# A change to a kernel

A Trainium2 kernel in raw Bass. Each change is traced through the code before it is run; then its result is given, and at the end why.

## The inputs

From the reference program:

~~~python
D_MODEL = 2048
BATCH = 1
SEQ = 256
DEPTH = 2
DEC_BATCH = 8
DEC_SEQ = 1
PAST_LEN = 2048
PAGE_SIZE = 128
N_A_LAYERS = DEPTH // 2
N_B_LAYERS = DEPTH - N_A_LAYERS
RMS_EPS = 1e-6
D_POOL = D_MODEL
POOL_WINDOWS = (2, 4, 8, 16)
N_POOL_GROUPS = len(POOL_WINDOWS)
POOL_GROUP_DIM = D_POOL // N_POOL_GROUPS
POOL_STATE = max(POOL_WINDOWS) - 1
HEAD_DIM = 128
DIL_PATTERNS = ((128, 1), (512, 4), (2048, 16))
N_DIL_GROUPS = len(DIL_PATTERNS)
HEADS_PER_GROUP = D_MODEL // 256
N_KV_HEADS = HEADS_PER_GROUP // 2
KV_DIM = N_KV_HEADS * HEAD_DIM
DIL_BLOCK = 128
MAX_WINDOW = max(w for w, _ in DIL_PATTERNS)
N_MEM = 256
MEM_HEADS = 4
MEM_HEAD_DIM = 128
MEM_DIM = MEM_HEADS * MEM_HEAD_DIM
D_FF = -(-8 * D_MODEL // (3 * 256)) * 256
kernel_name = 'yoco_pool_dilated_mem_decoder_step'
~~~

The reference program's inputs, by name, type and shape:

~~~text
x_prompt: float32 [1, 256, 2048]
x_sample: float32 [8, 1, 2048]
mem_prompt: float32 [1, 256, 2048]
state_pool: float32 [1, 8, 15, 2048]
cache_win_k: float32 [8, 2048, 4, 128]
cache_win_v: float32 [8, 2048, 4, 128]
cache_mem_k: float32 [2, 8, 256, 4, 128]
cache_mem_v: float32 [2, 8, 256, 4, 128]
norm_mix: float32 [2, 2048]
norm_mem_q: float32 [2, 2048]
norm_mem_kv: float32 [2, 2048]
norm_ffn: float32 [2, 2048]
pool_w_in: float32 [1, 2048, 2048]
pool_w_group: float32 [1, 4, 512, 512]
pool_scale: float32 [1, 2048]
pool_w_out: float32 [1, 2048, 2048]
norm_kv: float32 [2048]
w_k_shared: float32 [2048, 512]
w_v_shared: float32 [2048, 512]
dil_w_q: float32 [1, 2048, 3072]
dil_w_o: float32 [1, 1024, 2048]
mem_w_q: float32 [2, 2048, 512]
mem_w_k: float32 [2, 2048, 512]
mem_w_v: float32 [2, 2048, 512]
mem_w_o: float32 [2, 512, 2048]
ffn_w_gate: float32 [2, 2048, 5632]
ffn_w_up: float32 [2, 2048, 5632]
ffn_w_down: float32 [2, 5632, 2048]
norm_final: float32 [2048]
~~~

## The kernel

This version passes the check below. Parts that the changes do not touch are left out, as marked.

~~~python
from contextlib import ExitStack
import numpy as np
import concourse.bass as bass
from concourse import mybir
F32 = mybir.dt.float32
F32R = mybir.dt.float32r
ALU = mybir.AluOpType
ACT = mybir.ActivationFunctionType
AX = mybir.AxisListType
P = 128
D = 2048
DC = D // P
TP = 256
TS = 8
T = TP + TS
# ... lines 16 to 19 left out
KVH = 4
NG = 3
# ... lines 22 to 32 left out
GAIN = {"memkv": (0, 16), "mix": (32, 48), "memq": (64, 80), "ffn": (96, 112), "kv": (128,), "final": (144,),
        "scale": (160,)}
PHASES = [
# ... lines 36 to 43 left out
    ("dq", 24, 12), ("dk", 0, 16), ("do", 8, 8),
# ... lines 45 to 48 left out
N0, G0 = {}, {}
# ... lines 50 to 55 left out
TURN0, _t = {}, 0
for _name, _nb, _ni in PHASES:
    if _nb == 0:
        TURN0[_name] = _t
        _t += _ni
CACHED = [(("mem", 0), 7), (("mem", 1), 8), (("x", 0), 11), (("x", 1), 12), (("x", 2), 13), (("state", 0), 14)]
for _l in range(2):
    CACHED += [((f"mk{_l}", i), s) for i, s in enumerate((9, 10, 5, 9))]
    CACHED += [((f"mv{_l}", i), s) for i, s in enumerate((0, 1, 2, 9))]
    if _l == 0:
        CACHED += [(("dk", b), 15 + b) for b in range(TS)]
# ... lines 67 to 83 left out
SQ0 = {"memq0": 0, "ffn0": 1, "kv": 2, "memq1": 3, "ffn1": 4, "final": 5}
STAT = {"mem": 1, "mix0": 2, "memq0": 3, "ffn0": 4, "kv": 5, "memq1": 6, "ffn1": 7, "final": 8}
def trunk(nc, a, o):
    (y_p, y_s, pool_p, pool_s, wk_p, wv_p, k_s, v_s, mem_k_p, mem_v_p) = o
    ctx = ExitStack()
    with ctx:
        def sb(name, shape, dt=F32):
            return ctx.enter_context(nc.sbuf_tensor(name, shape, dt))
        def sem(name):
            return ctx.enter_context(nc.semaphore(name))
# ... lines 94 to 112 left out
        kv_flat = sb("kv_flat", [P, KVH * T + 2 * MEMD])
        KT = kv_flat[:, 0:KVH * T].rearrange("p (h t) -> p h t", h=KVH)
        V = kv_flat[:, KVH * T:KVH * T + 2 * MEMD].rearrange("p (c k) -> p c k", c=2)
        mask = sb("mask", [P, NG, 2 * P])
        ident = sb("ident", [P, P])
        ones = sb("ones", [P, P])
# ... lines 119 to 121 left out
        ssq = sb("ssq", [P, 2, T])
# ... lines 123 to 126 left out
        tmp = sb("tmp", [P, 2360])
        qd = att[:, 0:12 * T].rearrange("p (a g h t) -> p a g h t", a=2, g=NG, h=2)
        qm = att[:, 0:4 * T].rearrange("p (h t) -> p h t", h=NH_MEM)
        def KTb(b):
            home, at = ((att, 0), (kx, 0), (kx, 1548), (att, 1548))[b] if b < 4 else (xs_flat, (b - 4) * 1548)
            return home[:, at:at + 1548].rearrange("p (k j) -> p k j", k=12)
        def shared_rows(kind, b):
            late = (N0["do"] + 2) % NSPLIT, (N0["do"] + 3) % NSPLIT
            if kind == "dk":
# ... lines 136 to 140 left out
            return xs_flat[:, 4 * 1548:4 * 1548 + 1536] if b == 3 else KTb(b - 4).rearrange("p k j -> p (k j)")[:, 0:1536]
# ... lines 142 to 144 left out
        QzD = att[:, 3168:3936].rearrange("p (g b k h) -> p g b k h", g=NG, b=TS, k=KVH)
        QzM = att[:, 3936:4064].rearrange("p (b h c) -> p b h c", b=TS, h=NH_MEM)
        gateF = tmp[:, 0:2 * T].rearrange("p (m t) -> p m t", m=2)
        siluF = tmp[:, 2 * T:4 * T].rearrange("p (m t) -> p m t", m=2)
        upF = tmp[:, 4 * T:6 * T].rearrange("p (m t) -> p m t", m=2)
        UP = TP + 16
        U, Ta, Tb = (tmp[:, i * 2 * UP:(i + 1) * 2 * UP].rearrange("p (m t) -> p m t", m=2) for i in range(3))
        wsum = tmp[:, 6 * UP:6 * UP + 128].rearrange("p (m b) -> p m b", m=DC)
        ut = tmp[:, 6 * UP + 128:6 * UP + 128 + DC * 23].rearrange("p (m t) -> p m t", m=DC)
        usm = tmp[:, 2200:2216].rearrange("p (m b) -> p m b", m=2)
        us2 = tmp[:, 2216:2232].rearrange("p (m b) -> p m b", m=2)
        invc = tmp[:, 2232:2296].rearrange("p (g t) -> p g t", g=4)
        stage = att[:, 0:1024]
        stage2 = att[:, 1024:2048]
        stage_m = tmp[:, 0:1024]
        stage_u = kv_flat[:, 0:1024]
        zF = xs_flat[:, 0:16 * T].rearrange("p (j m t) -> p j m t", j=8, m=2)
        gain_rows = att[:, 2048:2304]
        VT = att[:, 2048:2048 + 4 * T].rearrange("p (h t) -> p h t", h=KVH)
        S = tmp[:, 0:1152]
# ... lines 165 to 171 stand in the diff
        PsDf = tmp[:, 0:774].rearrange("p (b j) -> p b j", b=2)
        PTzD = tmp[:, 776:1544].rearrange("p (g b k h) -> p g b k h", g=NG, b=TS, k=KVH)
        PTzM = tmp[:, 1808:2064].rearrange("p (k b h c) -> p k b h c", k=2, b=TS, h=NH_MEM)
        Os = tmp[:, 1552:1808].rearrange("p (b d) -> p b d", b=2)
        Vrep = tmp[:, 2064:2320].rearrange("p (b d) -> p b d", b=2)
        std = sb("std", [P, T])
        stdc = sb("stdc", [P, 3])
        sq = sb("sq", [P, 2, T])
        Vsm = sq[0:TS, :, :].rearrange("p m t -> p (m t)")[:, 0:MEMD]
        sq_flat = sq[:, :, :].rearrange("p m t -> p (m t)")
        PsM = sq[:, :, 0:TP]
        acc = ctx.enter_context(nc.psum_tensor("acc", [P, 4, 512], F32))
        ab = ctx.enter_context(nc.psum_tensor("ab", [P, 4, 512], F32))
        ident_in, gains_in, mask_in = sem("ident_in"), sem("gains_in"), sem("mask_in")
        raw_in = [[sem(f"raw_in{i}_{half}") for half in range(2)] for i in range(NSPLIT)]
        hi_ready, lo_ready = sem("hi_ready"), sem("lo_ready")
        half_used = sem("half_used")
        turned = sem("turned")
        acc_free = sem("acc_free")
        high_ready, low_ready = sem("high_ready"), sem("low_ready")
        xs_ready = sem("xs_ready")
        xs_high = sem("xs_high")
        h_ready = sem("h_ready")
        stat_ready, std_ready = sem("stat_ready"), sem("std_ready")
        sq_ready, sq_added = sem("sq_ready"), sem("sq_added")
        xhi_ready, rows_summed, diag_ready = sem("xhi_ready"), sem("rows_summed"), sem("diag_ready")
        silu_ready = sem("silu_ready")
        zeros_ready = sem("zeros_ready")
        s_ready, s_free = sem("s_ready"), sem("s_free")
        nb_ready, e_ready, p_ready = sem("nb_ready"), sem("e_ready"), sem("p_ready")
# ... lines 202 to 207 stand in the diff
        cached_in = [sem(f"cached_in{i}") for i in range(31)]
        y_ready = sem("y_ready")
        y_out = [sem("y_out0"), sem("y_out1")]
        rms_ready = sem("rms_ready")
        y_stored = sem("y_stored")
        stored = [sem("stored0"), sem("stored1")]
        out_done = sem("out_done")
        side_turned, side_free = sem("side_turned"), sem("side_free")
        vs_done = sem("vs_done")
        vrep_in = sem("vrep_in")
# ... lines 218 to 229 left out
        def weight_source(n):
# ... lines 231 to 250 left out
            if name == "dq":
                hp, g = divmod(i // 2, NG)
# ... lines 253 to 265 left out
        def cached(key, j=0):
# ... lines 267 to 269 left out
            if key == ("x", 0):
                return tmp[:, 0:BLK]
# ... lines 272 to 280 left out
            if key == ("dk", 0):
                return (mKT[:, 0, 0:2, :], mKT[:, 0, 2:4, :])[j].rearrange("p h t -> p (h t)") if j < 2 else mV[:, 0, 0, :]
            return shared_rows(*key)[:, j * MEMD:(j + 1) * MEMD]
        def load_cached(eng, key):
# ... lines 285 to 302 left out
            else:
                src = a["cache_win_k" if kind == "dk" else "cache_win_v"][i].rearrange("t h d -> t (h d)")
# ... lines 305 to 309 left out
        def landed(eng, n, half, more=0):
# ... lines 311 to 326 left out
        def _(eng):
# ... lines 328 to 349 left out
            def cols(w, k0, nk, c):
# ... lines 351 to 360 left out
            while n < NBLOCKS:
                name = [p for p, nb, _ in PHASES if nb and N0[p] <= n][-1]
                if name in in_loop and n == N0[name]:
# ... lines 364 to 366 left out
                    if name[2] == "g":
                        loop_blocks(name, turns, per, lambda i, j: cols(
                            a["ffn_w_gate" if j < 2 else "ffn_w_up"][l], 8 * (j % 2), 8, i * 256 + f0 * P))
                    else:
                        loop_blocks(name, turns, per, lambda i, j: cols(
# ... lines 372 to 379 left out
            for c in range(3):
                dst, src = (y_p[0, c * P:(c + 1) * P, :], raw[:, c, :]) if c < 2 else (y_s[:, 0, :], att[0:TS, 0:D])
                for k in range(2):
                    eng.wait_ge(y_out[k], c + 1)
                    cols = slice(k * 1024, (k + 1) * 1024)
                    eng.dma_start(dst[:, cols], src[:, cols]).then_inc(y_stored, 16)
            eng.wait_ge(y_stored, 16 * 6)
        @block.scalar
        def _(eng):
# ... lines 389 to 398 left out
            def root(k, width=T, cols=0):
                eng.wait_ge(stat_ready, k)
                if width:
                    last = nc.scalar.activation(std[:, 0:width], ab[:, 3, 0:width], ACT.Sqrt, bias=eps[:, :], scale=1.0 / D)
                if cols:
                    last = nc.scalar.activation(stdc[:, 0:2], ab[:, 3, 300:302], ACT.Sqrt, bias=eps[:, :], scale=1.0 / D)
                if cols == 3:
# ... lines 406 to 414 left out
            def side_copy(k, out):
                eng.wait_ge(side_turned, k + 1)
                rows, width = out.shape
                nc.scalar.copy(out, ab[0:rows, 0:2, :].rearrange("p b c -> p (b c)")[:, 0:width]).then_inc(side_free, 1)
            def copy_item(g, out, in_):
                eng.wait_ge(acc_free, g)
                nc.scalar.copy(out, in_).then_inc(acc_free, 1)
            def gain_column(gen, m):
                return GAIN["kv"][0] + m if gen == "kv" else GAIN[gen[:-1]][int(gen[-1])] + m
            def squares(gen, j, g):
                q = SQ0[gen]
                eng.wait_ge(acc_free, g + 1)
                if j > 1 or j and q:
                    eng.wait_ge(sq_added, 7 * q + j - 1)
                nc.scalar.activation((sq if j else ssq)[:, :, :], x[:, 2 * j:2 * j + 2, :], ACT.Square).then_inc(sq_ready, 1)
            def high_tiles(gen, m0, g=None):
                if g is not None:
                    eng.wait_ge(acc_free, g + 1)
                for m in (m0, m0 + 1):
                    c = gain_column(gen, m)
                    nc.scalar.activation(xs[:, m, 0, :], x[:, m, :], ACT.Copy, scale=gains[:, c:c + 1]).then_inc(xs_high, 1)
                if g is not None:
                    squares(gen, m0 // 2, g)
            def high_items(gen, l):
                upto(N0[f"mo{l}"] + 3)
                for i in range(4):
                    for j in range(2):
                        high_tiles(gen, 4 * i + 2 * j, G0[f"mo{l}"] + 2 * i + j)
# ... lines 443 to 448 left out
            def memory_queries(l):
# ... lines 450 to 453 left out
                root(STAT[f"memq{l}"])
# ... lines 455 to 478 left out
            def ffn(l):
                for part in range(3):
                    n, g, turns = N0[f"f{l}g{part}"], G0[f"f{l}g{part}"], PARTS[part] // 2
                    def turn(i):
                        hi(n + 2, 4 * i)
                        if part == 0 and isinstance(i, int):
                            root(STAT[f"ffn{l}"])
                            nc.scalar.preload_act_table(ACT.Silu)
                        hi(n + 3, 4 * i)
                        eng.wait_ge(acc_free, 2 * i + (g + 1))
# ... lines 489 to 510 left out
            def high_x(gen, m, src, width):
                c = GAIN[gen[:-1]][0 if gen == "memkv0" else int(gen[-1])] + m
                return nc.scalar.activation(xs[:, m, 0, 0:width], src, ACT.Copy, scale=gains[:, c:c + 1]).then_inc(xhi_ready, 1)
# ... lines 514 to 525 left out
            eng.wait_ge(acc_free, G0["xload"] + 1)
# ... lines 527 to 532 left out
            root(STAT["mem"], TP)
# ... lines 534 to 540 left out
            eng.wait_ge(std_ready, STAT["mem"] + 1)
# ... lines 542 to 551 left out
            root(STAT["mix0"])
            upto(N0["grp"] + 1)
            for gi in range(4):
                upto(N0["grp"] + gi + 2)
                for j in range(2):
                    g = G0["grp"] + 2 * gi + j
                    eng.wait_ge(half_used, 2 * (N0["grp"] + gi) + 1 + j)
                    eng.wait_ge(acc_free, g)
# ... lines 560 to 562 left out
                    last.then_inc(acc_free, 1)
# ... lines 564 to 575 left out
            root(STAT["kv"])
# ... lines 577 to 586 left out
            def dil_exp(h):
                c = 2 * (h == NH - 1)
                softmax_exp([(part, part, c + i, 4 + c + i) for i, part in enumerate(scores_of(h))])
            for hp in range(4):
                for j in range(6):
                    upto(N0["dq"] + 6 * hp + j + 2)
                    if hp == 0 and j == 1:
                        side_copy(SIDE["vt"], V.rearrange("p c k -> p (c k)"))
                        side_copy(SIDE["vt"] + 1, Vsm)
                    if hp and j in (0, 2):
                        dil_exp(2 * hp - 2 + j // 2)
            gk = G0["dk"]
# ... lines 599 to 610 stand in the diff
                softmax_exp([(PsDf[:, q, :], ab[:, q, 0:387], 16 + q, 20 + q)])
            dil_keys(0)
            dil_exp(6)
            dil_keys(1)
            dil_exp(7)
            for b in range(2, 6):
                dil_keys(b)
            dil_samples_exp(0)
            for b in range(6, TS):
# ... lines 620 to 628 left out
            for j in range(8):
                upto(N0["f1d2"] + 3 * (j // 2) + 4)
                squares("final", j, G0["f1d2"] + j)
            upto(NBLOCKS - 1)
            nc.scalar.preload_act_table(ACT.Sqrt)
            root(STAT["final"], 0, 3)
            for k in range(1, 6, 2):
                eng.wait_ge(turned, TURN0["y"] + k + 1)
# ... lines 637 to 641 left out
        def _(eng):
            mm = nc.tensor.matmul
# ... lines 644 to 647 left out
            def item_free(g, more=0):
                if g >= 2:
                    eng.wait_ge(acc_free, more + (g - 1))
            def products(out, s, col, tile, first, last):
                hi_, lo_ = tile
                w_hi, w_lo = whi[:, s, col:col + P], wlo[:, s, col:col + P]
                mm(out, w_hi, hi_, start=first, stop=False)
                mm(out, w_hi, lo_, start=False, stop=False)
                return mm(out, w_lo, hi_, start=False, stop=last)
            def xtile(k, width=T):
                return xs[:, k, 0, 0:width], xs[:, k, 1, 0:width]
            def htile(k, width=T):
                h, k = (hA, k) if k < 8 else (hB, k - 8)
                return h[:, k, 0, 0:width], h[:, k, 1, 0:width]
            def xs_wait(gen):
                return lambda k: eng.wait_ge(xs_ready, 16 * GEN[gen] + k + 1)
            def h_wait(base):
                return lambda k: eng.wait_ge(h_ready, base + k // 2 + 1) if k % 2 == 0 else None
            def pair_item(n, g, nb, tile, ready=None, nmore=0, gmore=0, width=T, after_first=None, halves=None):
                item_free(g, gmore)
                for i in range(nb):
                    for k in range(8):
# ... lines 670 to 673 left out
                        for m in range(2):
                            last = products(acc[:, 2 * (g % 2) + m, 0:width], (n + i) % NSPLIT, k * 256 + m * P,
                                            tile(8 * i + k, width), i == k == 0, i == nb - 1 and k == 7)
# ... lines 677 to 682 left out
            def pair_phase(name, items, nb, tile, ready=None, width=T, after_first=None):
                for j in range(items):
                    pair_item(N0[name] + nb * j, G0[name] + j, nb, tile, ready if j == 0 else None, width=width,
# ... lines 686 to 704 left out
            def value_phase(name, samples, tile=None, ready=None, after=None):
# ... lines 706 to 709 left out
                for i in range(4):
                    s = (n + i) % NSPLIT
                    for k in range(4):
# ... lines 713 to 716 left out
                        for c in range(3 if samples else 2):
                            out, t0, tn = (acc[:, 2 * (g % 2) + c, :], c * P, P) if c < 2 else (acc[0:TS, 2 * ((g + 1) % 2), :], TP, TS)
                            x_hi, x_lo = (part[:, t0:t0 + tn] for part in (tile or xtile)(4 * i + k))
                            w_hi, w_lo = whi[:, s, k * 512:(k + 1) * 512], wlo[:, s, k * 512:(k + 1) * 512]
                            mm(out, x_hi, w_hi, start=i == k == 0, stop=False)
                            mm(out, x_hi, w_lo, start=False, stop=False)
                            last = mm(out, x_lo, w_hi, start=False, stop=i == 3 and k == 3)
# ... lines 724 to 734 left out
            def turn_item(g, parts):
                item_free(g)
                for rows, j, n, src in parts:
                    last = nc.tensor.transpose(acc[0:rows, 2 * (g % 2) + j // 4, (j % 4) * P:(j % 4) * P + n],
                                               src, ident[0:src.shape[0], 0:src.shape[0]])
                last.then_inc(turned, 1)
            def row_statistics(k, d, samples):
                eng.wait_ge(diag_ready, d)
                for c in range(2):
                    last = mm(ab[:, 3, c * P:(c + 1) * P], ones[:, :], sq_flat[:, c * P:(c + 1) * P], start=True, stop=True)
# ... lines 745 to 760 stand in the diff
                sc, vo = 2 * (g % 2), 2 * ((g + 1) % 2)
                def scores(h):
                    eng.wait_ge(acc_free, g + h // 2 + 1)
                    if h == 0:
                        eng.wait_ge(kt_free, k0 + 4)
                    if h >= 2:
                        eng.wait_ge(e_ready, E0[f"m{l}"] + h - 1)
                    for q in range(2):
                        last = mm(ab[:, h % 2, q * TP:(q + 1) * TP], qm[:, h, q * P:(q + 1) * P], mKT[:, l, h, :],
# ... lines 770 to 778 left out
                def weigh(h):
# ... lines 780 to 783 left out
                    for k in range(2):
                        last = mm(ab[:, 3, o:o + TP], mV[:, l, k, h * P:(h + 1) * P], PTm[:, k, :], start=k == 0, stop=k == 1)
                    last.then_inc(o_ready, 1)
                def turn_keys(b):
                    key = (f"mk{l}", b // 2)
                    cached_landed(eng, key)
                    if b == 4:
                        eng.wait_ge(acc_free, g + 1)
# ... lines 792 to 800 left out
                def sample_scores(q):
                    eng.wait_ge(qz_ready, l + 1)
                    eng.wait_ge(kt_free, k0 + TS)
                    for h in range(NH_MEM):
                        for b in range(4 * q, 4 * q + 4):
                            r = 32 * (b % 4)
                            last = mm(acc[r:r + NH_MEM, sc + q, 0:TP], QzM[:, b, h, :], KTm(b)[:, h, :],
# ... lines 808 to 815 left out
                def sample_values(q, between=None):
# ... lines 817 to 819 left out
                    for k in range(2):
                        for h in range(NH_MEM):
                            for b in range(4 * q, 4 * q + 4):
                                rows = cached((f"mv{l}", b // 2)).rearrange("p (b k c) -> p b k c", b=2, k=2)
                                r = 32 * (b % 4)
                                last = mm(acc[r:r + NH_MEM, vo + q, 0:P], PTzM[:, k, b, h, :],
# ... lines 826 to 833 left out
                pair_item(n, g, 2, xtile, xs_wait(f"memq{l}"), after_first=lambda: statistics(STAT[f"memq{l}"]),
# ... lines 835 to 856 left out
            def dil_scores(h):
                a_, hh, kv = (h // 2) % 2, h % 2, h // 2
                eng.wait_ge(acc_free, G0["dq"] + 3 * (h // 2) + 3)
# ... lines 860 to 863 left out
                for g in range(NG):
                    mm(ab[:, g // 2, (g % 2) * TP:(g % 2 + 1) * TP], qd[:, a_, g, hh, P:TP], KT[:, kv, 0:TP],
                       start=True, stop=True)
                for g in range(NG):
                    last = mm(ab[:, 2, g * P:(g + 1) * P], qd[:, a_, g, hh, 0:P], KT[:, kv, 0:P], start=True, stop=True)
# ... lines 869 to 876 left out
            def dil_out(h):
                following(eng, pt_ready)
                v = slice((h // 2) * P, (h // 2 + 1) * P)
                mm(ab[:, 3, 0:TP], V[:, 0, v], PT[:, 0:TP], start=True, stop=False)
                mm(ab[:, 3, P:TP], V[:, 1, v], PT[:, TP:TP + P], start=False, stop=True).then_inc(o_ready, 1)
            gk = G0["dk"]
            def dil_turn_keys(b):
                cached_landed(eng, ("dk", b))
                for part in range(2):
                    turn_item(gk + 2 * b + part, [(P, i, P, cached(("dk", b), j // 4)[:, (j % 4) * P:(j % 4 + 1) * P])
# ... lines 887 to 892 stand in the diff
                    for kv in range(KVH):
                        for b in range(4 * q, 4 * q + 4):
                            r = 32 * (b % 4)
                            last = mm(ab[r:r + NH, q, g * 129:(g + 1) * 129], QzD[:, g, b, kv, :], KTb(b)[:, KVH * g + kv, :],
                                      start=g == kv == 0, stop=kv == KVH - 1, skip_group_check=True)
                            if g == NG - 1 and kv == KVH - 1:
                                last.then_inc(scored, 1)
            def dil_turn_samples(q):
                following(eng, p_ready)
                for g in range(NG):
                    last = nc.tensor.transpose(ab[:, 2, g * P:(g + 1) * P], PsD[:, q, g, 0:P], ident[:, :])
                last.then_inc(t_ready, 1)
            def dil_sample_values(q, between=None):
# ... lines 906 to 908 left out
                for g in range(NG):
                    for kv in range(KVH):
                        for b in range(4 * q, 4 * q + 4):
# ... lines 912 to 914 left out
                            last = mm(ab[r:r + NH, (3, 0)[q], 0:P], PTzD[:, g, b, kv, :],
                                      cached(("dv", b), g)[:, kv * P:(kv + 1) * P], start=g == kv == 0,
                                      stop=g == NG - 1 and kv == KVH - 1)
                            if g == NG - 1 and kv == KVH - 1:
# ... lines 919 to 924 left out
            def dil_last():
# ... lines 926 to 931 left out
                dil_turn_keys(3)
                dil_out(6)
                dil_turn_keys(4)
                dil_turn(7)
                dil_sample_scores(0)
                dil_out(7)
                dil_turn_keys(5)
                dil_turn_keys(6)
                dil_turn_samples(0)
# ... lines 941 to 948 stand in the diff
            eng.wait_ge(zeros_ready, 1)
            for c in range(2):
                cached_landed(eng, ("mem", c))
                for j in range(2):
                    turn_item(G0["memload"] + 2 * c + j, [(P, m, P, cached(("mem", c))[:, (8 * j + m) * P:(8 * j + m + 1) * P])
                                                          for m in range(8)])
            eng.wait_ge(gains_in, GAINS_IN)
            turn_item(G0["xload"], [(P, 0, P, gain_rows[:, 0:P]), (P, 1, 48, gain_rows[0:48, P:2 * P])])
            def memory_keys_out(l):
                eng.wait_ge(acc_free, G0[f"memk{l}"] + 2)
                turn_item(G0[f"memkt{l}"], [(P, 4 * c + h, P, mKT[:, l, h, c * P:(c + 1) * P])
                                            for c in range(2) for h in range(NH_MEM)])
            value_phase("memv0", False, None, xs_wait("memkv0"), lambda: row_statistics(STAT["mem"], 1, False))
            for c in range(3):
# ... lines 963 to 967 left out
                else:
# ... lines 969 to 972 left out
                    last.then_inc(turned, 1)
# ... lines 974 to 977 left out
            pair_phase("memk0", 2, 2, xtile, width=TP)
            value_phase("memv1", False, htile, lambda k: eng.wait_ge(low_ready, k + 1))
            memory_keys_out(0)
            pair_phase("memk1", 2, 2, htile, width=TP)
            memory_keys_out(1)
            pair_phase("win", 8, 2, xtile, xs_wait("mix0"), after_first=lambda: row_statistics(STAT["mix0"], 2, True))
# ... lines 984 to 991 left out
            def ffn(l):
                for part in range(3):
                    g_, d_ = f"f{l}g{part}", f"f{l}d{part}"
                    turns = PARTS[part] // 2
                    if part == 0:
                        pair_item(N0[g_], G0[g_], 2, xtile, xs_wait(f"ffn{l}"), after_first=lambda: statistics(STAT[f"ffn{l}"]))
# ... lines 998 to 1016 left out
            pair_phase("ksh", 2, 2, xtile, xs_wait("kv"), after_first=lambda: statistics(STAT["kv"]))
            def turn_shared(k, of, g):
                eng.wait_ge(acc_free, g + 2)
                side_turn(SIDE[k], [(P, 4 * c + h, P, of[:, h, c * P:(c + 1) * P]) for c in range(2) for h in range(KVH)])
            def turn_shared_samples(k, of):
                side_turn(SIDE[k] + 1, [(TS, h, P, of[:, h, TP:T]) for h in range(KVH)])
            keys = {0: lambda: turn_shared("kt", KT, G0["ksh"]), 1: lambda: turn_shared_samples("kt", KT)}
# ... lines 1024 to 1026 left out
            steps = [lambda h: dil_scores(h), lambda h: dil_scores(h + 1), lambda h: dil_turn(h), lambda h: dil_out(h),
                     lambda h: dil_turn(h + 1), lambda h: dil_out(h + 1)]
            for hp in range(4):
                for g in range(NG):
                    n, gi = N0["dq"] + 6 * hp + 2 * g, G0["dq"] + 3 * hp + g
                    first = (lambda hp=hp, g=g: steps[2 * g](2 * hp - 2)) if hp else None
                    pair_item(n, gi, 2, xtile, xs_wait("mix1") if hp == g == 0 else None, after_first=first,
                              halves=values if hp == g == 0 else None)
                    if hp:
                        steps[2 * g + 1](2 * hp - 2)
            dil_last()
            eng.wait_ge(h_ready, hd + NH + 1)
            pair_phase("do", 8, 1, htile)
            mem_layer(1)
# ... lines 1041 to 1049 stand in the diff
                    eng.wait_ge(std_ready, STAT["final"] + 1)
                elif k > 3:
                    eng.wait_ge(y_out[k % 2], 1)
                rows, t0 = (P, c * P) if c < 2 else (TS, TP)
                for m in range(8):
                    last = nc.tensor.transpose((ab if c == 1 else acc)[0:rows, 2 * (g % 2) + m // 4, (m % 4) * P:(m % 4 + 1) * P],
                                               xg[:, 8 * j + m, t0:t0 + rows], ident[:, :])
                last.then_inc(turned, 1)
        @block.vector
        def _(eng):
# ... lines 1060 to 1073 left out
            def banks(g, width=T):
                return acc[:, 2 * (g % 2):2 * (g % 2) + 2, 0:width]
            def columns(g):
                return acc[:, 2 * (g % 2):2 * (g % 2) + 2, :].rearrange("p b (s c) -> p (b s) c", c=P)
            def twice(ap):
                return ap.rearrange("p (o t) -> p o t", o=1).to_broadcast([P, 2, ap.shape[1]])
            def rms(k, width=T, cols=0, signal=None):
                eng.wait_ge(std_ready, k + 1)
                if width:
                    v.reciprocal(R[:, 0:width], std[:, 0:width])
                if cols:
                    v.reciprocal(Rc[:, 0:2], stdc[:, 0:2])
                if cols == 3:
# ... lines 1087 to 1090 left out
            def split_x(gain, m0, width=T):
                def dst(m, part):
                    return xs[:, m, part, 0:width]
                for m in (m0, m0 + 1):
                    v.tensor_scalar(dst(m, 0), x[:, m, 0:width], gains[:, gain + m:gain + m + 1], None, ALU.mult)
                eng.drain()
                for m in (m0, m0 + 1):
                    v.scalar_tensor_tensor(out=dst(m, 1), in0=x[:, m, 0:width], scalar=gains[:, gain + m:gain + m + 1],
                                           in1=dst(m, 0).bitcast(F32), op0=ALU.mult, op1=ALU.subtract).then_inc(xs_ready, 1)
            def low_tiles(gen, m0):
                for m in (m0, m0 + 1):
                    c = GAIN["kv"][0] + m if gen == "kv" else GAIN[gen[:-1]][int(gen[-1])] + m
                    eng.wait_ge(xs_high, XS0[gen] + m + 1)
                    v.scalar_tensor_tensor(out=xs[:, m, 1, :], in0=x[:, m, :], scalar=gains[:, c:c + 1],
                                           in1=xs[:, m, 0, :].bitcast(F32), op0=ALU.mult, op1=ALU.subtract).then_inc(xs_ready, 1)
            def add_x(g, m0):
                dst = x[:, m0:m0 + 2, :]
                v.tensor_tensor(dst, banks(g), dst, ALU.add).then_inc(acc_free, 1)
            def final_tiles(m0):
                eng.drain()
                for m in (m0, m0 + 1):
                    c = GAIN["final"][0] + m
                    last = v.tensor_scalar(xg[:, m, :], x[:, m, :], gains[:, c:c + 1], None, ALU.mult)
                last.then_inc(y_ready, 1)
            def split_h(h, t, src, tn=2):
# ... lines 1116 to 1118 left out
            def stage_item(g, k, rows, width=2 * 512):
                dst = (stage_u, stage2, stage_m, stage_u)[k]
                flat = acc[0:rows, 2 * (g % 2):2 * (g % 2) + 2, :].rearrange("p b c -> p (b c)")
                v.tensor_copy(dst[0:rows, 0:width], flat[:, 0:width]).then_inc(acc_free, 1)
            v.memset(ones[:, :], 1.0)
            v.memset(eps[:, :], EPS)
            v.memset(ab[:, :, :], 0.0).then_inc(zeros_ready, 1)
            for c in range(2):
                for j in range(2):
                    eng.wait_ge(turned, TURN0["memload"] + 2 * c + j + 1)
                    v.tensor_copy(memT[:, 8 * j:8 * j + 8, c * P:(c + 1) * P], columns(G0["memload"] + 2 * c + j)).then_inc(acc_free, 1)
            eng.wait_ge(turned, TURN0["xload"] + 1)
            v.tensor_copy(gains[:, :], acc[:, 2 * (G0["xload"] % 2), 0:176]).then_inc(acc_free, 1)
            eng.drain()
            def low_x(gen, m, src, width):
                c = GAIN[gen[:-1]][0 if gen == "memkv0" else int(gen[-1])] + m
                eng.wait_ge(xhi_ready, 16 * XHI[gen] + m + 1)
                v.scalar_tensor_tensor(out=xs[:, m, 1, 0:width], in0=src, scalar=gains[:, c:c + 1],
                                       in1=xs[:, m, 0, 0:width].bitcast(F32), op0=ALU.mult, op1=ALU.subtract).then_inc(xs_ready, 1)
# ... lines 1138 to 1147 left out
            def memory_keys(l, j):
                block_used(N0[f"memk{l}"] + 2 * j + 1)
                g = G0[f"memk{l}"] + j
                v.tensor_tensor(mKT[:, l, 2 * j:2 * j + 2, :], banks(g, TP), twice(R[:, 0:TP]), ALU.mult).then_inc(acc_free, 1)
            def memory_values(l):
# ... lines 1153 to 1156 left out
                last.then_inc(acc_free, 1)
            def memory_keys_staged(l):
                eng.wait_ge(turned, TURN0[f"memkt{l}"] + 1)
# ... lines 1160 to 1169 left out
            rms(STAT["mem"], TP, 2)
# ... lines 1171 to 1174 left out
            for c in range(3):
                for j in range(2 if c < 2 else 1):
                    g = G0["xt"] + 2 * c + j
                    eng.wait_ge(turned, TURN0["xt"] + 2 * c + j + 1)
                    if c < 2:
                        v.tensor_copy(x[:, 8 * j:8 * j + 8, c * P:(c + 1) * P], columns(g)).then_inc(acc_free, 1)
                    else:
                        v.tensor_copy(x[:, :, TP:T].rearrange("p (h m) b -> p m b h", h=2),
                                      acc[:, 2 * (g % 2), 0:P].rearrange("p (m b h) -> p m b h", b=TS, h=2)).then_inc(acc_free, 1)
                        eng.drain()
            upto(N0["memk0"] + 1)
            for j in range(2):
                g = G0["st"] + j
                eng.wait_ge(turned, TURN0["st"] + j + 1)
                for q in range(2):
                    w = 2 << (2 * j + q)
                    rows = columns(g)[:, 4 * q:4 * q + 4, 0:TS * NST].rearrange("p s (b t) -> p s b t", t=NST)
                    last = v.tensor_reduce(wsum[:, 8 * j + 4 * q:8 * j + 4 * q + 4, :], rows[:, :, :, NST - (w - 1):NST],
                                           AX.X, ALU.add)
                last.then_inc(acc_free, 1)
            upto(N0["memk0"] + 2)
            eng.wait_ge(stat_ready, STAT["mem"])
# ... lines 1197 to 1200 left out
            v.tensor_reduce(ssq[:, 0, 0:TS], squares.rearrange("p m b -> p b m"), AX.X, ALU.add).then_inc(diag_ready, 1)
# ... lines 1202 to 1222 left out
            v.memset(tmp[:, 0:6 * UP], 0.0)
            eng.drain()
            for j in range(8):
                n, g = N0["win"] + 2 * j, G0["win"] + j
                upto(n + 2)
                if j == 0:
                    eng.wait_ge(mask_in, 32)
                    rms(STAT["mix0"])
# ... lines 1231 to 1238 left out
                v.tensor_tensor(usm, b[:, :, TP:T], twice(R[:, TP:T]), ALU.mult).then_inc(acc_free, 1)
# ... lines 1240 to 1243 left out
                for i in range(gi + 1):
                    dst, first = (Ta, Tb)[i % 2], 2 * step - 1
                    v.tensor_tensor(dst[:, :, first:UP], src[:, :, first:UP], src[:, :, first - step:UP - step], ALU.add)
# ... lines 1247 to 1259 left out
            for gi in range(4):
                upto(N0["grp"] + gi + 2)
                for j in range(2):
                    block_used(N0["grp"] + gi)
                    eng.wait_ge(acc_free, G0["grp"] + 2 * gi + j + 1)
# ... lines 1265 to 1303 left out
            def mem_attention(l):
# ... lines 1305 to 1307 left out
                def queries(j):
                    block_used(n + 2 * j + 1)
                    v.tensor_tensor(qm[:, 2 * j:2 * j + 2, :], banks(g + j), twice(R[:, :]), ALU.mult).then_inc(acc_free, 1)
# ... lines 1311 to 1331 left out
                def samples_turned(q):
                    following(eng, t_ready)
                    cols = ab[:, q, 0:2 * P].rearrange("p (k m r) -> p k m r", k=2, r=32)
                    dst = PTzM.rearrange("p k b h c -> p k b (h c)")
                    for k in range(2):
                        last = v.tensor_copy(dst[:, k, 4 * q:4 * q + 4, 0:16:NH_MEM + 1], cols[:, k, :, 0:NH_MEM])
# ... lines 1338 to 1344 left out
                rms(STAT[f"memq{l}"])
# ... lines 1346 to 1396 left out
            def ffn(l, gen):
                for part in range(3):
                    n, g, turns = N0[f"f{l}g{part}"], G0[f"f{l}g{part}"], PARTS[part] // 2
                    e0 = 22 * l + sum(PARTS[:part]) // 2
                    def turn(i, h, t):
                        first = part == 0 and isinstance(i, int)
                        lo(n + 2, 4 * i)
                        if first:
                            rms(STAT[f"ffn{l}"])
                        lo(n + 3, 4 * i)
                        block_used(n + 1, 4 * i)
                        v.tensor_tensor(gateF, banks(g), twice(R[:, :]), ALU.mult).then_inc(acc_free, 1)
# ... lines 1409 to 1414 left out
                        v.tensor_tensor(upF, banks(g + 1), siluF, ALU.mult).then_inc(acc_free, 1)
# ... lines 1416 to 1419 left out
                    first = 0
                    if part == 0:
                        turn(0, hA, slice(0, 2))
                        first = 1
                    with eng.Fori(first, 4) as i:
# ... lines 1425 to 1427 left out
                    if part < 2:
                        nd, gd = N0[f"f{l}d{part}"], G0[f"f{l}d{part}"]
                        with eng.Fori(0, 4) as i:
                            for j in range(2):
# ... lines 1432 to 1435 left out
                                v.tensor_tensor(dst, banks(gd + j), dst, ALU.add).then_inc(acc_free, 1)
                        eng.drain()
                        at[0] = nd + 18
                    else:
                        at[0] = n + 4 * turns + 2
                        nd = N0[f"f{l}d2"]
                        for q in range(4):
                            upto(nd + 3 * q + 4)
                            for j in range(2):
                                block_used(nd + 3 * q + 2, half=1 + j)
                                add_x(G0[f"f{l}d2"] + 2 * q + j, 4 * q + 2 * j)
                                if gen is None:
                                    final_tiles(4 * q + 2 * j)
                                elif j:
                                    low_tiles(gen, 4 * q)
                            if gen is not None:
                                low_tiles(gen, 4 * q + 2)
# ... lines 1453 to 1455 left out
            for j in range(2):
                upto(n + 2 * j + 2)
                if j == 0:
                    rms(STAT["kv"])
                upto(n + 2 * j + 3)
                block_used(n + 2 * j + 1)
                v.tensor_tensor(KT[:, 2 * j:2 * j + 2, :], banks(G0["ksh"] + j), twice(R[:, :]), ALU.mult).then_inc(acc_free, 1)
            v.memset(Vrep, 0.0)
            for j in range(2):
# ... lines 1465 to 1468 left out
                        low_tiles("mix1", m)
                        if m == 2:
                            upto(N0["dq"] + 1)
                block_used(N0["vsh"] + 2 * j + 1)
                v.tensor_tensor(VT[:, 2 * j:2 * j + 2, :], banks(G0["vsh"] + j), twice(R[:, :]), ALU.mult).then_inc(acc_free, 1)
            upto(N0["dq"] + 1)
            for m in range(DC // 2, DC, 2):
                low_tiles("mix1", m)
            eng.wait_ge(stored[0], STORED[4])
# ... lines 1478 to 1484 stand in the diff
                S0 = lower.rearrange("p (g j) -> p g j", g=NG)
# ... lines 1486 to 1491 stand in the diff
                upper, lower = scores_of(h)
                d = 2 * (h == NH - 1)
                inverses(d)
                for (src, w, o_) in ((upper, TP, 0), (lower, P, TP)):
                    v.tensor_tensor(Pn[:, o_:o_ + w], src[:, 0:w], src[:, w:2 * w], ALU.add)
                eng.drain()
                for (src, w, o_) in ((upper, TP, 0), (lower, P, TP)):
                    v.tensor_tensor(Pn[:, o_:o_ + w], Pn[:, o_:o_ + w], src[:, 2 * w:3 * w], ALU.add)
                eng.drain()
                for i, (w, o_) in enumerate(((TP, 0), (P, TP))):
                    last = v.tensor_scalar(Pn[:, o_:o_ + w], Pn[:, o_:o_ + w], small[:, 12 + d + i:13 + d + i], None, ALU.mult)
                last.then_inc(p_ready, 1)
            def dil_turned():
                following(eng, t_ready)
                v.tensor_copy(PT[:, :], ab[:, 3, 0:384]).then_inc(pt_ready, 1)
# ... lines 1507 to 1514 stand in the diff
                    upto(n + 2)
                    if j % 2:
                        block_used(n)
                        dst = qd[:, hp % 2, j // 2]
                        v.tensor_tensor(dst, banks(g), twice(R[:, :]), ALU.mult).then_inc(acc_free, 1)
                        eng.drain()
# ... lines 1521 to 1526 stand in the diff
            def dil_samples_probabilities(q):
                inverses(16 + q, 1)
                v.tensor_scalar(PsDf[:, q, :], PsDf[:, q, :], small[:, 28 + q:29 + q], None, ALU.mult).then_inc(p_ready, 1)
                eng.drain()
                v.tensor_reduce(small[:, 8 + q:9 + q], PsD[:, q, :, P], AX.X, ALU.add)
            def dil_samples_turned(q):
                following(eng, t_ready)
                cols = ab[:, 2, 0:3 * P].rearrange("p (g m r) -> p g m r", g=NG, r=32)
                dst = PTzD.rearrange("p g b k h -> p g b (k h)")
                for c in range(2):
                    last = v.tensor_copy(dst[:, :, 4 * q:4 * q + 4, c::NH + 2], cols[:, :, :, c:NH:2])
                last.then_inc(pt_ready, 1)
            def dil_samples_rows(q):
# ... lines 1540 to 1565 stand in the diff
            eng.drain()
            for j in range(8):
                n = N0["do"] + j
                upto(n + 2)
                block_used(n)
                add_x(G0["do"] + j, 2 * j)
                if j < 7:
                    upto(n + 3)
                low_tiles("memq1", 2 * j)
            mem_layer(1)
            ffn(1, None)
            rms(STAT["final"], 0, 3, rms_ready)
            for k in range(0, 6, 2):
                eng.wait_ge(turned, TURN0["y"] + k + 1)
                rows, dst, src, r = output_item(k)
                v.tensor_scalar(dst, src, r, None, ALU.mult).then_inc(y_out[0], 1)
        @block.gpsimd
        def _(eng):
# ... lines 1584 to 1590 stand in the diff
            def taken(g):
                eng.wait_ge(acc_free, g + 1)
            def load_memory_rows(l):
                eng.wait_ge(half_used, 2 * N0[f"mq{l}"])
                load_cached(eng, (f"mk{l}", 2))
                eng.wait_ge(kt_ready, KT0[f"m{l}"] + 2)
                load_cached(eng, (f"mk{l}", 3))
                eng.wait_ge(half_used, 2 * (N0[f"mq{l}"] + 4))
                for i in range(3):
# ... lines 1600 to 1618 left out
            for j in range(2):
                eng.wait_ge(side_free, SIDE["ut"] + j + 1)
                src, cols = (stage_m, stage_u)[j], slice(1024 * j, 1024 * (j + 1))
                eng.dma_start(pool_p[0, 0, :, cols], src[0:NST, :]).then_inc(stored[j], 16)
                eng.dma_start(pool_s[0, :, NST - 1, cols], src[NST:NST + TS, :]).then_inc(stored[j], 16)
# ... lines 1624 to 1638 left out
            load_cached(eng, ("dk", 0))
            eng.wait_ge(scored, SC0["m0"] + TS)
            for b in (1, 2):
                load_cached(eng, ("dk", b))
            eng.wait_ge(vs_done, 16)
            for b in range(TS):
                r = 32 * (b % 4)
                dst = Vrep[r:r + NH, b // 4, :]
                src = v_s[b, 0].rearrange("k (o d) -> k o d", o=1).to_broadcast([KVH, 2, P])
                eng.dma_start(dst, src).then_inc(vrep_in, 16)
            eng.wait_ge(half_used, 2 * (N0["do"] - 1))
            for key in (("dk", 3), ("dv", 0)):
                load_cached(eng, key)
            eng.wait_ge(half_used, 2 * N0["do"])
            for key in [("dk", b) for b in range(4, TS)] + [("dv", b) for b in range(1, 4)]:
# ... lines 1654 to 1661 left out
            add_squares("final")
# ... lines 1663 to 1670 left out
_OUTS = [(1, TP, D), (TS, 1, D), (1, 1, NST, D), (1, TS, NST, D), (1, TP, KVH, P), (1, TP, KVH, P), (TS, 1, KVH, P),
         (TS, 1, KVH, P), (2, 1, TP, NH_MEM, P), (2, 1, TP, NH_MEM, P)]
# ... lines 1673 to 1694 left out
~~~

## The check

Each version is built for the chip and then run in the instruction-level simulator with its race detector on. The run must end, and the outputs must be finite and agree with the reference within bounds. A version can fail by a data race, a semaphore race, a deadlock, NaN or inf, wrong values, a read of memory that it has not written, or a refusal by the build. The simulator fills memory that was never written with NaN and refuses most reads of bytes that still belong to an earlier tile.

## Change 1, to the kernel above

~~~diff
--- before.py
+++ after.py
@@ -165,7 +165,7 @@
         def scores_of(h):
             return (kx[:, 3096:3864], xs_flat[:, 7744:8128]) if h == NH - 1 else (S[:, 0:768], S[:, 768:1152])
         Pn = tmp[:, 1152:1536]
-        PT = tmp[:, 1536:1920]
+        PT = tmp[:, 1552:1936]
         Pm = tmp[:, 0:1024].rearrange("p (a q j) -> p a q j", a=2, q=2)
         PTm = tmp[:, 1024:1536].rearrange("p (k t) -> p k t", k=2)
         PsD = tmp[:, 0:774].rearrange("p (b g j) -> p b g j", b=2, g=NG)
@@ -202,6 +202,7 @@
         t_ready, pt_ready = sem("t_ready"), sem("pt_ready")
         o_ready, os_ready = sem("o_ready"), sem("os_ready")
         scored = sem("scored")
+        own_keys = sem("own_keys")
         kt_ready, kt_free = sem("kt_ready"), sem("kt_free")
         qz_ready = sem("qz_ready")
         v_used = sem("v_used")
@@ -599,12 +600,13 @@
             def dil_keys(b):
                 if b in (0, 3):
                     eng.wait_ge(s_ready, NH_MEM + (NH - 2 if b == 0 else NH))
-                for part in range(2):
+                for part in range(1 if b == TS - 1 else 2):
                     g = gk + 2 * b + part
                     eng.wait_ge(turned, TURN0["dk"] + 2 * b + part + 1)
-                    if part:
+                    if part == (b < TS - 1):
+                        eng.wait_ge(turned, TURN0["dk"] + 2 * b + 2)
                         nc.scalar.copy(KTb(b)[:, :, P].rearrange("p (g k) -> p g k", g=NG),
-                                       KT[:, :, TP + b].rearrange("p (o k) -> p o k", o=1).to_broadcast([P, NG, KVH]))
+                                       KT[:, :, TP + b].rearrange("p (o k) -> p o k", o=1).to_broadcast([P, NG, KVH])).then_inc(own_keys, 1)
                     copy_item(g, KTb(b)[:, 6 * part:6 * part + 6, 0:P],
                               acc[:, 2 * (g % 2):2 * (g % 2) + 2, :].rearrange("p b (s c) -> p (b s) c", c=P)[:, 0:6, :])
             def dil_samples_exp(q):
@@ -745,16 +747,18 @@
                 if samples:
                     last = mm(ab[:, 3, TP:T], ones[:, :], ssq[:, 0, 0:TS], start=True, stop=True)
                 last.then_inc(stat_ready, 1)
-            def statistics(k, width=T, cols=0):
+            def statistics(k):
                 eng.wait_ge(sq_added, 7 * (k - 2))
-                for m in range(2 if width else 0):
-                    last = mm(ab[:, 3, 0:width], ones[:, :], ssq[:, m, 0:width], start=m == 0, stop=m == 1)
-                for c in range(cols):
+                for m in range(2):
+                    last = mm(ab[:, 3, 0:T], ones[:, :], ssq[:, m, :], start=m == 0, stop=m == 1)
+                last.then_inc(stat_ready, 1)
+            def final_statistics(of, first):
+                for c in range(3):
                     tn = P if c < 2 else TS
                     for m in range(2):
-                        last = mm(ab[0:tn, 3, 300 + c:301 + c], ssq[:, m, c * P:c * P + tn], ones[:, 0:1],
-                                  start=m == 0, stop=m == 1)
-                last.then_inc(stat_ready, 1)
+                        last = mm(ab[0:tn, 3, 300 + c:301 + c], of[:, m, c * P:c * P + tn], ones[:, 0:1],
+                                  start=first and c == m == 0, stop=not first and m == 1, skip_group_check=True)
+                return last
             def mem_attention(l):
                 n, g = N0[f"mq{l}"], G0[f"mq{l}"]
                 h0, k0 = H0[f"m{l}"], KT0[f"m{l}"]
@@ -887,6 +891,7 @@
                                                   for i, j in enumerate(range(6 * part, 6 * part + 6))])
             def dil_sample_scores(q):
                 eng.wait_ge(acc_free, gk + 8 * q + 8)
+                eng.wait_ge(own_keys, 4 * q + 4)
                 if q == 0:
                     eng.wait_ge(s_free, NH)
                 for g in range(NG):
@@ -941,8 +946,8 @@
                 dil_turn_keys(7)
                 dil_sample_scores(1)
                 dil_sample_values(0)
+                dil_turn_samples(1)
                 dil_turn_outputs(0)
-                dil_turn_samples(1)
                 dil_sample_values(1)
                 dil_turn_outputs(1)
             eng.wait_ge(ident_in, 16)
@@ -1041,9 +1046,12 @@
             for k in range(6):
                 c, j = divmod(k, 2)
                 g = G0["y"] + k
+                if k == 1:
+                    eng.wait_ge(sq_added, 7 * SQ0["final"] + 6)
+                    final_statistics(ssq, True)
+                    eng.wait_ge(sq_ready, 8 * SQ0["final"] + 8)
+                    final_statistics(sq, False).then_inc(stat_ready, 1)
                 eng.wait_ge(y_ready, 4 * j + 4)
-                if k == 3:
-                    statistics(STAT["final"], 0, 3)
                 if k < 2:
                     item_free(g)
                 elif k == 3:
@@ -1478,7 +1486,7 @@
             eng.wait_ge(stored[1], STORED[5])
             v.memset(QzD, 0.0)
             eng.drain()
-            def dil_max(h):
+            def dil_masked(h):
                 following(eng, s_ready)
                 upper, lower = scores_of(h)
                 S1 = upper.rearrange("p (g j) -> p g j", g=NG)
@@ -1486,6 +1494,8 @@
                 v.tensor_tensor(S1, ab[:, 0:2, :].rearrange("p b (g j) -> p (b g) j", j=TP)[:, 0:NG, :], mask[:, :, :], ALU.add)
                 v.tensor_tensor(S0, ab[:, 2, 0:384].rearrange("p (g j) -> p g j", g=NG), mask[:, :, P:2 * P], ALU.add).then_inc(s_free, 1)
                 eng.drain()
+            def dil_max(h):
+                upper, lower = scores_of(h)
                 c = 2 * (h == NH - 1)
                 maxima([(upper, c, AX.X), (lower, c + 1, AX.X)])
             def dil_probabilities(h):
@@ -1507,8 +1517,8 @@
             def dil_finish(h):
                 following(eng, o_ready)
                 head_out(h, 0)
-            steps = [lambda h: (dil_max(h), dil_probabilities(h)), lambda h: None,
-                     lambda h: (dil_turned(), dil_max(h + 1), dil_probabilities(h + 1)), lambda h: dil_finish(h), lambda h: dil_turned(), lambda h: dil_finish(h + 1)]
+            steps = [lambda h: (dil_masked(h), dil_max(h), dil_probabilities(h)), lambda h: None,
+                     lambda h: (dil_turned(), dil_masked(h + 1), dil_max(h + 1), dil_probabilities(h + 1)), lambda h: dil_finish(h), lambda h: dil_turned(), lambda h: dil_finish(h + 1)]
             for hp in range(4):
                 for j in range(6):
                     n, g = N0["dq"] + 6 * hp + j, G0["dq"] + 3 * hp + j // 2
@@ -1521,6 +1531,11 @@
                         v.tensor_copy(QzD[:, j // 2, :, hp, 2 * hp:2 * hp + 2], dst[:, :, TP:T].rearrange("p h b -> p b h"))
                     if hp:
                         steps[j](2 * hp - 2)
+            def dil_last_key_copied():
+                g = G0["dk"] + 2 * TS - 1
+                eng.wait_ge(turned, TURN0["dk"] + 2 * TS)
+                eng.wait_ge(acc_free, g)
+                v.tensor_copy(KTb(TS - 1)[:, 6:12, 0:P], columns(g)[:, 0:6, :]).then_inc(acc_free, 1)
             def dil_samples_max(q):
                 eng.wait_ge(scored, SC0["dil"] + 4 * q + 4)
                 maxima([(ab[:, q, 0:387], 16 + q, AX.X)])
@@ -1540,26 +1555,29 @@
                 eng.wait_ge(v_used, VU0["dil"] + 4 * q + 4)
                 v.scalar_tensor_tensor(out=Os[:, q, :], in0=Vrep[:, q, :], scalar=small[:, 8 + q:9 + q],
                                        in1=ab[:, (3, 0)[q], 0:P], op0=ALU.mult, op1=ALU.add).then_inc(os_ready, 1)
+            dil_masked(6)
             dil_max(6)
+            dil_masked(7)
+            dil_probabilities(6)
             dil_max(7)
-            dil_probabilities(6)
             dil_turned()
+            dil_finish(6)
             dil_probabilities(7)
-            dil_finish(6)
             dil_turned()
-            dil_finish(7)
             v.memset(PTzD, 0.0)
             eng.drain()
             dil_samples_max(0)
+            dil_finish(7)
             dil_samples_probabilities(0)
             dil_samples_turned(0)
+            dil_last_key_copied()
             dil_samples_max(1)
             dil_samples_probabilities(1)
             eng.wait_ge(vrep_in, 16 * TS)
             dil_samples_rows(0)
+            dil_samples_turned(1)
             following(eng, t_ready)
             samples_out(acc[:, 0, 0:P], NH, 0)
-            dil_samples_turned(1)
             dil_samples_rows(1)
             following(eng, t_ready)
             samples_out(acc[:, 1, 0:P], NH, 1).then_inc(h_ready, 1)
@@ -1584,7 +1602,7 @@
             gp = nc.gpsimd
             def add_squares(gen):
                 q = SQ0[gen]
-                for j in range(1, 8):
+                for j in range(1, 7 if gen == "final" else 8):
                     eng.wait_ge(sq_ready, 8 * q + j + 1)
                     gp.tensor_tensor(ssq[:, :, :], ssq[:, :, :], sq[:, :, :], ALU.add).then_inc(sq_added, 1)
                     eng.drain()
~~~

### Trace

1. The hunks, in order.
- `PT` moves from tmp[1536:1920] to tmp[1552:1936].
- A semaphore `own_keys` is added.
- Scalar `dil_keys`: b=7 does part 0 only. The own-key column copy waits for both parts and increments `own_keys`.
- `statistics` loses its options. `final_statistics` accumulates into ab bank 3, columns 300..302.
- `dil_sample_scores` also waits for `own_keys`.
- On the tensor engine `dil_turn_samples(1)` now precedes `dil_turn_outputs(0)`.
- The final statistics move to k == 1 in two passes, over ssq and then sq.
- `dil_max` splits into `dil_masked` and `dil_max`. The vector tail is reordered, and vector copies the last key part.
- GpSimd adds 6 instead of 7 square tiles for "final".

2. PT. Its neighbours are Pn 1152:1536, PTzD 776:1544, Os 1552:1808, PTzM 1808:2064 and Vrep from 2064. Could the new `v.memset(PTzD, 0.0)`, now ahead of `dil_finish(7)`, destroy PT while `dil_out(7)` reads it? The old PT shared 1536:1544 with PTzD; the new one starts at 1552, so it does not. The memset also covers Pn, whose last reader is `dil_turn(7)`. The preceding `dil_turned()` waits t_ready for that. In this tail Os is first written in `dil_samples_rows(0)`, after `dil_finish(7)` has waited o_ready. PT's 16 new columns 1920:1936 lie in PTzM. The memory layer that refills PTzM comes later; its clearing lines are left out, but PT already overlapped PTzM at 1808:1920. Vrep starts at 2064, beyond PT.

3. Scalar `dil_keys`. For b=0, part runs 0, 1, and `part == (b < TS - 1)` is true at part 1. For b=3 it is the same. For b=7 the only part is 0 and the comparison is 0 == False, which is true. So `own_keys` gets exactly 8 increments, and waits for 4 and 8 can be met. Does the b=7 wait for `turned` 2*7+2 deadlock? Part 1 of `dil_turn_keys(7)` has g=gk+15, and `item_free` asks for acc_free >= gk+14. The two copies of b=6 supply that, so part 1 does not need scalar's copy of gk+14.

4. Vector's copy: `eng.wait_ge(turned, TURN0["dk"] + 2 * TS)`, then acc_free >= gk+15, then `KTb(TS - 1)[:, 6:12, 0:P]` from `columns(g)[:, 0:6, :]`. Both are [128, 6, 128], and the vector engine may read PSUM and write SBUF. Its increment makes acc_free gk+16, which `dil_sample_scores(1)` waits for. It has seen scalar's increment first, so the two increments are ordered. KTb(7) is xs_flat 4644:6192. The dv row block begins at 4*1548=6192, so a load there does not touch it. Column P, written by scalar, is disjoint from 0:P. Later xs tiles follow vector's own `add_x`, so the next writers of those bytes come after this copy.

5. Is there a cycle in the vector tail? Vector: masked 6, max 6, masked 7, probabilities 6, max 7, turned, finish 6, probabilities 7, turned, memset, samples max 0, finish 7. Scalar: exp(6) needs max(6). exp(7) needs max(7), which needs exp(6). Tensor: `dil_turn_keys(3)` needs scalar keys(2), after exp(7). max(7) stands before vector's first `dil_turned`, so this closes. `dil_out(6)` precedes `dil_turn(7)`, so moving finish(6) ahead of probabilities(7) adds no cycle. It also puts the read of ab bank 3 before p_ready. The lines 926 to 931 are left out, but masked(7) stood before probabilities(6) in the old order as well.

6. `dil_samples_max(0)` waits for `dil_sample_scores(0)`, issued before `dil_out(7)`. That needs acc_free gk+8 and own_keys 4, both from keys 0..3. s_free NH comes from masked(7). After it `dil_out(7)` needs only PT from `dil_turned`. Scalar's exp of samples 0 may now run beside finish(7). It reads ab bank 0 and writes tmp 0:387, while finish(7) works on the head output. S of head 6 in tmp was consumed by probabilities(6); head 7 uses kx and xs_flat. `dil_sample_values(0)` uses PTzD from `dil_samples_turned(0)`, after finish(7), before it overwrites ab bank 3. Its waits at 906 to 908 are left out, but the order on vector is the right one. `dil_turn_samples(0)`, which precedes it on the tensor engine, already waits p_ready after finish(7).

7. `dil_last_key_copied` waits for turn_keys(7), issued after `dil_turn_samples(0)`. Vector has passed `dil_samples_turned(0)` by then. turn_keys(7) needs scalar keys(6), after exp of samples 0, whose maximum is already given. No cycle.

8. The swapped transposes. Tensor now gives t_ready for samples 1, then outputs 0. Vector consumes `dil_samples_turned(1)`, then `samples_out(acc[:, 0, 0:P])`; the orders match. `dil_turn_samples(1)` overwrites ab bank 2, which samples_turned(0) read. Its p_ready comes from probabilities(1), later on vector, so the read is over; the Trainium skill gives vector's queue as strict FIFO. `dil_turn_outputs(0)` needs os_ready from rows(0), which stands before samples_turned(1) on vector; no cycle. samples_turned(1) fills b 4..7 of PTzD, and values(0) had finished by the v_used wait in rows(0).

9. `dil_masked` ends in a drain before any `maxima`. `c` is now set in `dil_max`, and `upper, lower` are recomputed there. The loop steps call both in the old order. max(7) uses columns 2 and 3 of the statistics, head 6 columns 0 and 1. No stale operand appears.

10. Final squares. GpSimd adds j=1..6, so sq_added ends at 35+6=41. Scalar's `squares("final", 7)` waits 7*5+7-1=41, then raises sq_ready to 48. Tensor waits 41 and 48. ssq thus holds tiles 0..6 and sq tile 7, so the sum is complete. No printed wait asks for 42; `statistics(STAT["final"])` would have, and its call is gone. Lines 1663 to 1670 are left out.

11. Accumulation bits. The first matmul, c=m=0, has start=True with 128 output partitions. By the Trainium skill's PSUM page that clears the bits of the whole bank in all written quadrants. Columns 301 and 302 then start with clear bits, overwrite on m=0 and add on m=1. The second pass has start=False everywhere and adds. Could a later start clear column 300? `first and c == m == 0` is true only once. `skip_group_check=True` covers the interleaving of groups.

12. Placement at k == 1. Is bank 3 overwritten before scalar reads it? k=2 and k=3 transpose into ab, in different bank pairs. The `std_ready` wait at k == 3 guards the pair containing bank 3 if G0["y"] is even. Is it? The old code ran statistics at k == 3 after the k=2 transposes, so that alone does not settle it. Counting pairs: every listed phase shown has an even number of items except xload (1), memv0, memv1, memkt0, memkt1 (1 each) and xt (5). These add up to an even 10, and FFN items come in pairs. The full list is left out, but the printed counts give an even start. With k=2 in banks 0 and 1, bank 3 stays intact.

13. Can tensor stall at k == 1? Its waits depend on scalar squares and GpSimd adds, fed by `add_x` for down-projection items already issued. None needs a y item. stat_ready then reaches 8, which `root(STAT["final"], 0, 3)` waits for.

14. No fault was found. The riskiest access is the vector copy into KTb(7), closed by its `turned` and acc_free waits and by the gk+16 wait. The next is the split final accumulation, closed by its single start. What remains is risk in lines left out around bank parity and the tail. The forecast is a pass.

Verdict before the run: it passes the check (chance of passing: 87 in 100).

### Result

The version passed the check. It also gave the right result on a Trainium2 chip.

## Why change 1 passed

A near version failed with a data race:

~~~text
RaceCondition: Single-core race (core 0)
WRITE(tmp) without proper synchronization with prior op WRITE(tmp) which is DVE instruction #1099, but this WRITE is only synchronized with DVE instructions through #1098.
Prior Instruction I-15711 : DVE TensorCopy wait:S[t_ready]>=16 out=[dt.float32@tmp_set+1536:[[2360, 128], [1, 384]]] in=[dt.float32@ab_set+1536:[[2048, 128], [1, 384]]]  update:S[pt_ready]++1
Current Instruction I-15712 : DVE Memset out=[dt.float32@tmp_set+776:[[2360, 128], [1, 768]]] mode=Const constant=0 
~~~

From that version to this one:

~~~diff
--- before.py
+++ after.py
@@ -166,5 +166,5 @@
             return (kx[:, 3096:3864], xs_flat[:, 7744:8128]) if h == NH - 1 else (S[:, 0:768], S[:, 768:1152])
         Pn = tmp[:, 1152:1536]
-        PT = tmp[:, 1536:1920]
+        PT = tmp[:, 1552:1936]
         Pm = tmp[:, 0:1024].rearrange("p (a q j) -> p a q j", a=2, q=2)
         PTm = tmp[:, 1024:1536].rearrange("p (k t) -> p k t", k=2)
@@ -758,5 +758,5 @@
                     for m in range(2):
                         last = mm(ab[0:tn, 3, 300 + c:301 + c], of[:, m, c * P:c * P + tn], ones[:, 0:1],
-                                  start=first and m == 0, stop=not first and m == 1, skip_group_check=True)
+                                  start=first and c == m == 0, stop=not first and m == 1, skip_group_check=True)
                 return last
             def mem_attention(l):
~~~

The easiest place to break was the earlier `v.memset(PTzD, 0.0)`. Before change 1, `dil_finish(7)` stood between the last `dil_turned()` and this memset. Its wait on `o_ready` follows `dil_out(7)`, which waits on `pt_ready`, so both the copy into PT and the reads of PT were over.

After the change the memset follows that copy with no wait or drain between. PTzD is tmp 776:1544. The line `PT = tmp[:, 1552:1936]` leaves no common column, so neither the copy nor the matmuls of `dil_out(7)` can meet the memset.

In the near version PT was `tmp[:, 1536:1920]` and shared the 8 columns 1536:1544 with PTzD. The message names exactly this pair: a DVE TensorCopy at tmp+1536, 384 wide, and a DVE Memset at tmp+776, 768 wide, ordered only through #1098. The deciding rule is the message's: program order on the vector queue does not by itself order two writes to the same bytes.

The same memset could also zero columns that `dil_out(7)` still reads; the message does not name that pair. The final statistics hold because `start=first and c == m == 0` starts once, so by the Trainium skill's PSUM page the written bits of column 300 survive until the second pass. The near version's `start=first and m == 0` started again at c=1, which clears those bits, so the second pass would have overwritten the first sum in column 300. That is a second fault, which the message does not report.

The trace in hindsight. The forecast was right. Step 2 decided it: it placed the moved memset against PT, found the shared 1536:1544 of the old layout and closed it with 1552. It asked only about `dil_out(7)` reading PT, not about the vector's own copy, but the disjoint ranges close both. Step 11 closed the accumulation.

One remark is false: step 12 says that the old placement of the statistics does not settle the parity of `G0["y"]`. With an odd `G0["y"]` the k=2 transposes would fill banks 2 and 3, and the old statistics at k == 3 would overwrite columns 300 to 302 of bank 3 before vector, which waits for those statistics, could read them. The earlier version passed, so `G0["y"]` is even, as the step concluded by counting. Recounted: acc_free gk+14, gk+15 and gk+16, KTb(7) 4644:6192, squares 41, 48 and 42.

Steps 6 and 8 lean on left-out waits. Step 12 inferred an even `G0["y"]` from a phase table not printed in full. The pass settles these for the simulator, and the right result was also obtained on the chip.

To carry over. When a memset moves ahead of a wait that used to separate it from an earlier copy on the same engine, compare the column ranges of the two views of the shared buffer, and require either disjoint ranges or a wait or drain between them.
